# Rebalanced start-up loads, layer-boundary ordering and last-layer combine in the two-layer retention, pooling and MoE kernel

A Trainium2 kernel in raw Bass, reviewed for correctness before it was run.

## The reference

~~~python
import math
import jax, jax.numpy as jnp
from jax import lax
import numpy as np
D_MODEL = 1024
BATCH = 1
SEQ = 512
DEPTH = 2
RET_HEADS = 4
RET_QK_DIM = 128
RET_V_DIM = 256
RET_QK_W = RET_HEADS * RET_QK_DIM
RET_V_W = RET_HEADS * RET_V_DIM
RET_CHUNK = 128
ROPE_BASE = 10000.0
POOL_WINDOWS = (2, 4, 8, 16)
POOL_GROUPS = 4
POOL_GROUP_DIM = D_MODEL // 8
POOL_W = POOL_GROUPS * POOL_GROUP_DIM
N_BRANCH = 2
IN_W = 2 * RET_QK_W + 2 * RET_V_W + POOL_W + N_BRANCH * D_MODEL
IN_SPLITS = (RET_QK_W, 2 * RET_QK_W, 2 * RET_QK_W + RET_V_W, 2 * RET_QK_W + 2 * RET_V_W,
             2 * RET_QK_W + 2 * RET_V_W + POOL_W, 2 * RET_QK_W + 2 * RET_V_W + POOL_W + D_MODEL)
N_EXPERTS = 16
N_GROUPS = 4
EXPERTS_PER_GROUP = N_EXPERTS // N_GROUPS
TOP_K = 2
D_EXPERT = D_MODEL // 2
MOE_BLOCK = 256
EPS = 1e-6
kernel_name = "hybrid_retention_pool_grouped_moe_adaln"
def rmsnorm(x, g):
    xf = x.astype(jnp.float32)
    y = xf * lax.rsqrt(jnp.mean(xf * xf, axis=-1, keepdims=True) + EPS)
    return y.astype(x.dtype) * g
def modulate(h, shift, scale):
    return h * (1.0 + scale[:, None, :]) + shift[:, None, :]
def rotary(t, pos):
    d = t.shape[-1]
    freqs = ROPE_BASE ** (-jnp.arange(0, d, 2, dtype=jnp.float32) / d)
    ang = pos[:, None] * freqs[None, :]
    cos = jnp.cos(ang).astype(t.dtype)
    sin = jnp.sin(ang).astype(t.dtype)
    t1, t2 = t[..., : d // 2], t[..., d // 2:]
    return jnp.concatenate([t1 * cos - t2 * sin, t1 * sin + t2 * cos], axis=-1)
def retention_chunkwise(q, k, v):
    b, h, s, dk = q.shape
    dv = v.shape[-1]
    c = RET_CHUNK
    n = s // c
    dt = q.dtype
    log_gamma = jnp.log(1.0 - 2.0 ** (-5.0 - jnp.arange(h, dtype=jnp.float32)))
    idx = jnp.arange(c, dtype=jnp.float32)
    rel = idx[:, None] - idx[None, :]
    causal = rel >= 0
    decay_in = jnp.where(causal[None], jnp.exp(log_gamma[:, None, None] * jnp.where(causal, rel, 0.0)[None]), 0.0)
    xi = jnp.exp(log_gamma[:, None] * (idx[None, :] + 1.0))
    zeta = jnp.exp(log_gamma[:, None] * (c - 1.0 - idx[None, :]))
    gamma_c = jnp.exp(log_gamma * c).astype(dt)
    qc = q.reshape(b, h, n, c, dk)
    kc = k.reshape(b, h, n, c, dk)
    vc = v.reshape(b, h, n, c, dv)
    scores = jnp.einsum('bhncd,bhnmd->bhncm', qc, kc) * decay_in[None, :, None].astype(dt)
    y_inner = jnp.einsum('bhncm,bhnme->bhnce', scores, vc)
    kv = jnp.einsum('bhnmd,bhnme->nbhde', kc * zeta[None, :, None, :, None].astype(dt), vc)
    def step(state, kv_n):
        return state * gamma_c[None, :, None, None] + kv_n, state
    _, prev = lax.scan(step, jnp.zeros((b, h, dk, dv), dt), kv)
    y_cross = jnp.einsum('bhncd,nbhde->bhnce', qc * xi[None, :, None, :, None].astype(dt), prev)
    return (y_inner + y_cross).reshape(b, h, s, dv)
def head_norm(y):
    yf = y.astype(jnp.float32)
    return (yf * lax.rsqrt(jnp.mean(yf * yf, axis=-1, keepdims=True) + EPS)).astype(y.dtype)
def multiscale_pool(u, pool_w, pool_scale):
    b, s, _ = u.shape
    ug = u.reshape(b, s, POOL_GROUPS, POOL_GROUP_DIM)
    cs = jnp.cumsum(ug.astype(jnp.float32), axis=1)
    cs = jnp.pad(cs, ((0, 0), (1, 0), (0, 0), (0, 0)))
    t = jnp.arange(s)
    win = jnp.array(POOL_WINDOWS, dtype=jnp.int32)
    lo = jnp.maximum(t[:, None] + 1 - win[None, :], 0)
    gidx = jnp.arange(POOL_GROUPS)[None, :]
    window_sum = cs[:, 1:] - cs[:, lo, gidx]
    count = jnp.minimum(t[:, None] + 1, win[None, :]).astype(jnp.float32)
    mix = (window_sum / count[None, :, :, None] - ug.astype(jnp.float32)).astype(u.dtype)
    y = jnp.einsum('bsgc,gcd->bsgd', mix, pool_w).reshape(b, s, POOL_W)
    return y * pool_scale
def mixer(h, w_in, w_ret_o, pool_w, pool_scale, w_pool_o, w_out):
    b, s, _ = h.shape
    proj = h @ w_in
    q, k, v, g, u, a_ret, a_pool = jnp.split(proj, IN_SPLITS, axis=-1)
    def heads(t, d):
        return t.reshape(b, s, RET_HEADS, d).transpose(0, 2, 1, 3)
    pos = jnp.arange(s, dtype=jnp.float32)
    qh = rotary(heads(q, RET_QK_DIM), pos)
    kh = rotary(heads(k, RET_QK_DIM), pos) * (RET_QK_DIM ** -0.5)
    y = retention_chunkwise(qh, kh, heads(v, RET_V_DIM))
    y = head_norm(y).transpose(0, 2, 1, 3).reshape(b, s, RET_V_W)
    y_ret = (jax.nn.silu(g) * y) @ w_ret_o
    y_pool = multiscale_pool(u, pool_w, pool_scale) @ w_pool_o
    merged = jax.nn.sigmoid(a_ret) * y_ret + jax.nn.sigmoid(a_pool) * y_pool
    return merged @ w_out
def route(hf, w_router, b_router):
    t = hf.shape[0]
    logits = (hf @ w_router).astype(jnp.float32) + b_router.astype(jnp.float32)
    probs = jax.nn.softmax(logits, axis=-1)
    grouped = probs.reshape(t, N_GROUPS, EXPERTS_PER_GROUP)
    group_score = lax.top_k(grouped, TOP_K)[0].sum(-1)
    sel_group = jnp.argmax(group_score, axis=-1)
    in_group = jnp.take_along_axis(grouped, sel_group[:, None, None], axis=1)[:, 0]
    top_p, top_local = lax.top_k(in_group, TOP_K)
    expert_idx = sel_group[:, None] * EXPERTS_PER_GROUP + top_local
    weights = top_p / jnp.sum(top_p, axis=-1, keepdims=True)
    return expert_idx, weights
def moe(h, w_router, b_router, w_gate, w_up, w_down):
    b, s, d = h.shape
    t = b * s
    hf = h.reshape(t, d)
    expert_idx, weights = route(hf, w_router, b_router)
    a = t * TOP_K
    e_flat = expert_idx.reshape(a)
    tok_flat = jnp.arange(a, dtype=jnp.int32) // TOP_K
    w_flat = weights.reshape(a)
    order = jnp.argsort(e_flat)
    e_sorted = e_flat[order]
    counts = jnp.bincount(e_flat, length=N_EXPERTS)
    padded = ((counts + MOE_BLOCK - 1) // MOE_BLOCK) * MOE_BLOCK
    start = jnp.cumsum(counts) - counts
    pad_end = jnp.cumsum(padded)
    pad_start = pad_end - padded
    dest = pad_start[e_sorted] + (jnp.arange(a) - start[e_sorted])
    n_slots = a + N_EXPERTS * MOE_BLOCK
    n_blocks = n_slots // MOE_BLOCK
    slot_tok = jnp.zeros((n_slots,), jnp.int32).at[dest].set(tok_flat[order])
    slot_w = jnp.zeros((n_slots,), jnp.float32).at[dest].set(w_flat[order])
    block_e = jnp.minimum(jnp.searchsorted(pad_end, jnp.arange(n_blocks) * MOE_BLOCK, side='right'), N_EXPERTS - 1)
    xb = hf[slot_tok].reshape(n_blocks, MOE_BLOCK, d)
    def expert_block(args):
        xblk, e = args
        return (jax.nn.silu(xblk @ w_gate[e]) * (xblk @ w_up[e])) @ w_down[e]
    yb = lax.map(expert_block, (xb, block_e))
    y_slots = yb.reshape(n_slots, d) * slot_w[:, None].astype(yb.dtype)
    return jax.ops.segment_sum(y_slots, slot_tok, num_segments=t).reshape(b, s, d)
def setup_inputs(seed: int = 0) -> dict:
    key = jax.random.key(seed)
    ks = jax.random.split(key, 20)
    f32 = jnp.float32
    nrm = lambda k, shape, sc: jax.random.normal(k, shape, f32) * sc
    return {
        "x": nrm(ks[0], (BATCH, SEQ, D_MODEL), 1.0),
        "c": nrm(ks[1], (BATCH, D_MODEL), 1.0),
        "w_ada": nrm(ks[2], (DEPTH, D_MODEL, 6 * D_MODEL), 0.5 * D_MODEL ** -0.5),
        "b_ada": nrm(ks[3], (DEPTH, 6 * D_MODEL), 0.02),
        "norm1_g": 1.0 + nrm(ks[4], (DEPTH, D_MODEL), 0.02),
        "norm2_g": 1.0 + nrm(ks[5], (DEPTH, D_MODEL), 0.02),
        "w_in": nrm(ks[6], (DEPTH, D_MODEL, IN_W), D_MODEL ** -0.5),
        "w_ret_o": nrm(ks[7], (DEPTH, RET_V_W, D_MODEL), RET_V_W ** -0.5),
        "pool_w": nrm(ks[8], (DEPTH, POOL_GROUPS, POOL_GROUP_DIM, POOL_GROUP_DIM), POOL_GROUP_DIM ** -0.5),
        "pool_scale": 1.0 + nrm(ks[9], (DEPTH, POOL_W), 0.1),
        "w_pool_o": nrm(ks[10], (DEPTH, POOL_W, D_MODEL), POOL_W ** -0.5),
        "w_out": nrm(ks[11], (DEPTH, D_MODEL, D_MODEL), D_MODEL ** -0.5),
        "w_router": nrm(ks[12], (D_MODEL, N_EXPERTS), D_MODEL ** -0.5),
        "b_router": nrm(ks[13], (N_EXPERTS,), 0.01),
        "w_e_gate": nrm(ks[14], (DEPTH, N_EXPERTS, D_MODEL, D_EXPERT), D_MODEL ** -0.5),
        "w_e_up": nrm(ks[15], (DEPTH, N_EXPERTS, D_MODEL, D_EXPERT), D_MODEL ** -0.5),
        "w_e_down": nrm(ks[16], (DEPTH, N_EXPERTS, D_EXPERT, D_MODEL), D_EXPERT ** -0.5),
        "final_g": 1.0 + nrm(ks[17], (D_MODEL,), 0.02),
    }
def reference(x, c, w_ada, b_ada, norm1_g, norm2_g, w_in, w_ret_o, pool_w, pool_scale, w_pool_o, w_out,
              w_router, b_router, w_e_gate, w_e_up, w_e_down, final_g):
    cond = jax.nn.silu(c)
    for l in range(DEPTH):
        mod = cond @ w_ada[l] + b_ada[l]
        sh1, sc1, g1, sh2, sc2, g2 = jnp.split(mod, 6, axis=-1)
        h = modulate(rmsnorm(x, norm1_g[l]), sh1, sc1)
        x = x + g1[:, None, :] * mixer(h, w_in[l], w_ret_o[l], pool_w[l], pool_scale[l], w_pool_o[l], w_out[l])
        h = modulate(rmsnorm(x, norm2_g[l]), sh2, sc2)
        x = x + g2[:, None, :] * moe(h, w_router, b_router, w_e_gate[l], w_e_up[l], w_e_down[l])
    return rmsnorm(x, final_g)
_drawn_inputs = setup_inputs
def setup_inputs(seed=0):
    import zlib
    import numpy as np
    out = dict(_drawn_inputs(seed))
    spreads = {}
    factors = {}
    for name, (base, spread) in spreads.items():
        noise = np.random.default_rng([zlib.crc32(name.encode()), seed]).standard_normal(out[name].shape)
        drawn = base * np.exp(spread * noise) if base else spread * noise
        out[name] = __import__('jax').numpy.asarray(drawn.astype(out[name].dtype))
    for name, factor in factors.items():
        out[name] = (out[name] * factor).astype(out[name].dtype)
    return out
~~~

## The kernel before

This version passed the check below.

Parts that the change does not touch are left out, as marked.

~~~python
from contextlib import ExitStack
import numpy as np
import concourse.bass as bass
from concourse import mybir
F32 = mybir.dt.float32
F32R = mybir.dt.float32r
I32 = mybir.dt.int32
ALU = mybir.AluOpType
ACT = mybir.ActivationFunctionType
AX = mybir.AxisListType.X
P = 128
D = 1024
T = 512
DEPTH = 2
NT = T // P
HEADS = 4
DK = 128
DV = 256
WINDOWS = (2, 4, 8, 16)
NE = 16
NG = 4
EPS = 1e-6
CAP = 128
LEVELS = T // CAP
XG_SLOTS = 4
NOV = 2 * T // CAP - 1
GROUPS = [("q", 4), ("k", 4), ("v0", 4), ("v1", 4), ("u", 4), ("g0", 4), ("g1", 4), ("ap0", 4), ("ar0", 4),
          ("P0", 2), ("R0", 4), ("ap1", 4), ("P1", 2), ("ar1", 4), ("R1", 4), ("O0", 4), ("O1", 4)]
NAMES = [g for g, _ in GROUPS]
W_IN_COLUMN = {"q": 0, "k": 1, "v0": 2, "v1": 3, "g0": 4, "g1": 5, "u": 6, "ar0": 7, "ar1": 8, "ap0": 9, "ap1": 10}
FIRST = {g: sum(n for _, n in GROUPS[:i]) for i, (g, _) in enumerate(GROUPS)}
LAST = {g: FIRST[g] + n - 1 for g, n in GROUPS}
NGROUP = len(GROUPS)
MIX = sum(n for _, n in GROUPS)
EXP = 12
PROD = MIX + EXP * NE
NADA = 12
ADA_PIECES = 4
RAW_SLOTS = 8
W_SLOTS = 4
PRE = 4 * ADA_PIECES
RAW_MIX = MIX + NADA * ADA_PIECES
RAW = RAW_MIX + EXP * NE
PIECES = PRE + DEPTH * RAW
AHEAD = 8
LANDS = 16 * (RAW - AHEAD) // RAW_SLOTS
# ... lines 47 to 49 left out
ADA_GROUPS = [g for g, (name, n) in enumerate(GROUPS) if n == ADA_PIECES and name[0] not in "qO"]
ADA_AFTER = {g + 1: a for a, g in enumerate(ADA_GROUPS)}
# ... lines 52 to 61 left out
STREAM = layer_stream()
RAW_OF_W = {s[1]: r for r, s in enumerate(STREAM) if s[0] == "w"}
RAW_OF_ADA = {s[1:]: r for r, s in enumerate(STREAM) if s[0] == "ada"}
ORDER = [["u", "q", "k", "v0", "v1"] + NAMES[5:]] + [NAMES] * (DEPTH - 1)
PLACE = [{name: g for g, name in enumerate(names)} for names in ORDER]
HEADS_AFTER = 4
# ... lines 68 to 74 left out
UNUSED = {PRE + (DEPTH - 1) * RAW + r for (a, j), r in RAW_OF_ADA.items() if a >= columns(DEPTH - 1)}
STORES = [sum(len(range(p, columns(i), 2)) for i in range(DEPTH)) for p in range(2)]
UNIT_LIST = [("h1", 8), ("q", 4), ("k", 4), ("y", 8), ("pw", 4), ("h2", 8)]
UNITS = dict(UNIT_LIST)
UNIT0 = {name: sum(n for _, n in UNIT_LIST[:i]) for i, (name, _) in enumerate(UNIT_LIST)}
NUNIT = sum(UNITS.values())
SPLIT_LIST = [u for u in UNIT_LIST if u[0] not in ("q", "k", "h2")]
Y_UNITS = {"ap0": {2: (0, 1), 3: (2, 3)}, "ar0": {0: (4, 5), 1: (6, 7)}}
PW_UNITS = {2: (0, 1), 3: (2, 3)}
Y_AT = {("ap0", 2, 0): 0, ("ap0", 2, 2): 1, ("ap0", 3, 0): 2, ("ap0", 3, 2): 3,
        ("ar0", 0, 1): 4, ("ar0", 0, 3): 5, ("ar0", 1, 1): 6, ("ar0", 1, 2): 7}
PW_AT = {("ar0", 2, 0): 0, ("ar0", 2, 2): 1, ("ar0", 3, 0): 2, ("ar0", 3, 1): 3}
SPLIT0 = {name: sum(n for _, n in SPLIT_LIST[:i]) for i, (name, _) in enumerate(SPLIT_LIST)}
NSPLIT = sum(n for _, n in SPLIT_LIST)
CONST_WIDTH = [("ident", P), ("causal", P), ("before", P), ("ones", P), ("iota", P), ("early", 64),
# ... lines 90 to 92 left out
CONST_AT = {}
NCONST = 0
# ... lines 95 to 97 left out
RING_FROM, RING_TO = RAW_SLOTS + AHEAD, EXP * NE - W_SLOTS - 2
RING = (4, 5, 6, 7, 2, 3, 0, 1)
RING_END = (2, 3, 4, 5, 2, 3)
LEAD = [W_SLOTS, W_SLOTS + 1] + [W_SLOTS + 2] * (NE - 2) + [0]
EARLY = 2
# ... lines 103 to 108 left out
FIRST_W = 4
GAMMA = [1.0 - 2.0 ** (-5.0 - h) for h in range(HEADS)]
GAMMA_C = [g ** P for g in GAMMA]
def constants():
# ... lines 113 to 121 left out
    put("iota", np.tile(i, (P, 1)))
    early = [1.0 / np.minimum(np.arange(16) + 1.0, w) for w in WINDOWS]
    put("early", np.tile(np.stack(early), (P, 1, 1)))
# ... lines 125 to 128 left out
    put("rev16", np.tile(16 - np.arange(16), (P, 1)))
    put("rev4", np.tile(4 - np.arange(4), (P, 1)))
    put("ecap", np.tile(CAP * np.arange(16), (P, 1)))
    put("blockid", np.tile(np.arange(NOV), (P, 1)))
    put("eid", np.tile(np.arange(16), (P, 1)))
# ... lines 134 to 142 left out
def build(nc, w, x_in, c_in, consts, rotary, ada_rows, pool_w, pool_scale, final_g, out):
    mod = nc.dram_tensor("mod_rows", (DEPTH * NADA, 512), F32, kind="Internal").ap()
    x_state = nc.dram_tensor("x_state", (P, NT * D), F32, kind="Internal").ap()
    h_rows = nc.dram_tensor("h_rows", (2 * T, D), F32, kind="Internal").ap()
    y_rows = nc.dram_tensor("y_rows", (2 * T, D), F32, kind="Internal").ap()
    h_tiles = h_rows.rearrange("(j t p) d -> t p j d", j=2, t=NT)
    y_tiles = y_rows.rearrange("(j t p) d -> t p j d", j=2, t=NT)
    with ExitStack() as ctx:
        def sem(name):
            return ctx.enter_context(nc.semaphore(name))
# ... lines 153 to 169 left out
        A = region(32)
# ... lines 171 to 196 left out
        B = region(16)
# ... lines 198 to 203 left out
        C = region(16)
# ... lines 205 to 305 left out
        ps = ctx.enter_context(nc.psum_tensor("ps", [P, 8, 512], F32))
# ... lines 307 to 424 left out
        OV_STEPS = 22
        STORED = (32 + 16 * (NE // 2), 32 + 16 * (NE // 2 - 1))
        PAIR_DMAS = (16, 16, 16, 32)
        ADD_BANK = [(0, 2, 6, 6)] * (DEPTH - 1) + [(0, 2, 6, 2)]
        PAIRS_AT = W_SLOTS
# ... lines 430 to 436 left out
        def _(sp):
            def load(piece, s, used):
# ... lines 439 to 443 left out
                source = l * RAW + PRE + stored_piece(l, r)
                sp.dma_start(raw[:, s], w[bass.ds(source, 1)].rearrange("o p n -> (o p) n")).then_inc(landed[s], 16)
            def first_load(piece, s):
                sp.dma_start(raw[:, s], w[bass.ds(piece, 1)].rearrange("o p n -> (o p) n")).then_inc(landed[s], 16)
            def column_half_load(a, j, part, semaphore):
                cols = slice(256 * part, 256 * part + 256)
# ... lines 450 to 452 left out
            def first_w_load(q):
                sp.dma_start(first_w[:, q], w[bass.ds(PRE + stored_piece(0, q), 1)].rearrange("o p n -> (o p) n")
                             ).then_inc(first_w_landed[q], 16)
            def x_load(t):
                sp.dma_start(x[:, t], x_in[:, t * D:(t + 1) * D]).then_inc(x_landed[t], 16)
            def pairs_load(l):
                for p in range(2):
                    sp.wait_ge(row_stored[p], (l + 1) * STORED[p])
                sp.wait_ge(w_used, w_done(l, MIX + RING_TO - 7))
                for t in range(2):
                    sp.dma_start(pair_early[t][:], y_tiles[t]).then_inc(pair_in[t], 16)
                sp.dma_start(pair_2[:], y_tiles[2]).then_inc(pair_in[2], 16)
                for j in range(2):
                    sp.dma_start(pair_3[j][:], y_tiles[3][:, j]).then_inc(pair_in[3], 16)
            def first_q_load(j):
                sp.wait_ge(first_used, 3)
                sp.sem_inc(landed[W_SLOTS + j], 16)
                first_load(PRE + stored_piece(0, W_SLOTS + j), W_SLOTS + j)
            for t in range(NT):
                x_load(t)
            for j in range(ADA_PIECES):
                column_half_load(2, j, 0, left_landed[j])
            first_w_load(0)
            for j in range(ADA_PIECES):
                column_half_load(2, j, 1, landed[j])
            first_w_load(1)
            for j in range(ADA_PIECES):
                first_load(ADA_PIECES * 3 + j, ADA_PIECES + j)
            first_w_load(2)
            first_w_load(3)
            sp.wait_ge(first_used, 2)
            for j in range(ADA_PIECES):
                first_load(j, j)
            first_q_load(0)
            first_q_load(1)
            for j in range(ADA_PIECES):
                sp.wait_ge(column_used, j + 1)
                first_load(ADA_PIECES + j, j)
            first_q_load(2)
            first_q_load(3)
            sp.wait_ge(column_used, 2 * ADA_PIECES)
            for l in range(DEPTH):
                for r in range(0 if l else RAW_SLOTS, RAW_MIX + RAW_SLOTS):
# ... lines 496 to 528 left out
            return (w_lo, w_lo_more)[ring_slot(p) // W_SLOTS][:, ring_slot(p) % W_SLOTS]
        def pieces_during(e):
            return iter(range(LEAD[e], EXP + LEAD[e + 1]))
        def expert_piece(e, n):
            r = e * EXP + n
            return ahead[:, r - RAW_SLOTS] if RAW_SLOTS <= r < RAW_SLOTS + AHEAD else raw[:, r % RAW_SLOTS]
        def stream_piece(l, q, r):
            return first_w[:, q] if l == 0 and q < FIRST_W else raw[:, r % RAW_SLOTS]
        @block.scalar
        def _(act):
            act.sem_inc(state_ready, 3)
            act.dma_start(cond_raw[:], c_in).then_inc(c_landed, 16)
            act.wait_ge(c_landed, 16)
            act.activation(cond[:], cond_raw[:], ACT.Sigmoid).then_inc(cond_sig, 1)
            act.dma_start(first_rows[:], ada_rows[0:4].rearrange("a (i p) -> (a i) p", p=P)).then_inc(first_rows_landed, 16)
            act.activation(spare[:], cond_raw[:, 0:1], ACT.Sqrt, scale=0.0)
            act.wait_ge(consts_landed, 16)
            act.activation(ones_r[:], k("ones"), ACT.Copy).then_inc(ones_ready, 1)
            def hi(l, q, r):
                if l == 0 and q < FIRST_W:
                    act.wait_ge(first_w_landed[q], 16)
                else:
                    act.wait_ge(landed[r % RAW_SLOTS], land_value(l, r))
                act.wait_ge(w_used, l * PROD + (q + 1))
                act.activation(w_hi[:, q % W_SLOTS], stream_piece(l, q, r), ACT.Copy).then_inc(w_hi_ready, 1)
            def early_high(l, q):
                r = RAW_OF_W[q]
                act.wait_ge(landed[r % RAW_SLOTS], land_value(l, r))
                act.wait_ge(w_used, l * PROD + (q + 1) - W_SLOTS - 2)
                act.activation(w_hi[:, q % W_SLOTS], raw[:, r % RAW_SLOTS], ACT.Copy).then_inc(early_hi, 1)
            def row_deviations(t):
                act.activation(squares[:], x[:, t], ACT.Square, accum_out=x_ss[:, t:t + 1])
                act.drain()
                deviation(t)
            def deviation(t):
                act.activation(x_std[:, t:t + 1], x_ss[:, t:t + 1], ACT.Sqrt, bias=k("eps"),
                               scale=1.0 / D).then_inc(x_std_ready, 1)
            def first_half_squares(t):
# ... lines 567 to 576 left out
            def x_copy(l, t, halves=(0, 1)):
                for j in halves:
                    n = 2 * t + j
                    act.wait_ge(unit_ready, unit_value(l, "h2", n))
                    act.activation(hT[:, 4 * j:4 * j + 4, t * P:(t + 1) * P],
                                   ps[:, 4 + (UNIT0["h2"] + n) % 2].rearrange("p (a b) -> p a b", a=4),
                                   ACT.Copy).then_inc(unit_free, 1)
            def last_parts_copy(l):
                act.wait_ge(parts_ready, l * 2 + 2)
                act.activation(lg_parts[:, 3 * P:T], ps[:, 1, 0:P], ACT.Copy).then_inc(parts_copied, 1)
            def unit_hi_half(l, name, n, dst, scale=1.0):
                act.wait_ge(unit_ready, unit_value(l, name, n))
                bank = 4 + (UNIT0[name] + n) % 2
                act.activation(dst, ps[:, bank].rearrange("p (a b) -> p a b", a=4) if len(dst.shape) == 3 else ps[:, bank],
                               ACT.Copy, scale=scale).then_inc(unit_hi, 1)
            def norm_hi(l, name, t):
                for j in range(2):
                    unit_hi_half(l, name, 2 * t + j, hT_hi[:, 4 * j:4 * j + 4, t * P:(t + 1) * P])
            def retention_head(l, h):
                for n in range(3):
                    i = 3 * h + n
                    act.wait_ge(kv_used, l * 12 + (i + 1 + 2))
                    act.activation(state[:, n], kv_sum[:, n], ACT.Copy, scale=GAMMA_C[h]).then_inc(state_ready, 1)
                for n in range(NT):
                    act.wait_ge(y_read, l * 16 + (4 * h + n + 1 + 2))
# ... lines 602 to 615 left out
            def read_group(l, g):
                name = ORDER[l][g]
                for t in range(NT):
# ... lines 619 to 628 left out
                    elif name == "u":
                        if t == 0 and l:
                            act.wait_ge(x_saved, l * 16)
                        acc_wait(l, g, t)
                        act.activation(u[:, t], ps[:, t], ACT.Copy).then_inc(acc_free, 1)
                    elif name in ("g0", "g1"):
                        acc_wait(l, g, t)
# ... lines 636 to 661 left out
            def copy_rows(l, name, t):
                g = PLACE[l][name]
                acc_wait(l, g, t)
                dst = (q_rot if name == "q" else k_rot)[:, t]
                act.activation(dst, ps[:, t], ACT.Copy).then_inc(acc_free, 1)
            def merged_high(l, b):
                act.wait_ge(merged_add, l * 8 + (b + 1))
                act.activation(hT_hi[:, b], merged[:, b // 4, b % 4], ACT.Copy).then_inc(merged_hi, 1)
            def during(l, name, j):
                if name == "q" and l:
                    copy_rows(l, "q", j)
                elif name in ("v0", "v1"):
                    which, dst = ("q", qT) if name == "v0" else ("k", kT)
                    act.wait_ge(unit_ready, unit_value(l, which, j))
                    act.activation(dst[:, :, j * P:(j + 1) * P],
                                   ps[:, 4 + (UNIT0[which] + j) % 2].rearrange("p (a b) -> p a b", a=HEADS),
                                   ACT.Copy).then_inc(unit_free, 1)
                elif name in Y_UNITS and j in Y_UNITS[name]:
                    act.wait_ge(mix_ready, l + 1)
# ... lines 681 to 689 left out
            def expert(l, e):
                E = l * NE + e
# ... lines 692 to 694 left out
                def hi_e(n):
# ... lines 696 to 704 left out
                    else:
                        act.wait_ge(w_used, w_done(l, MIX + before))
                    act.activation(ring_hi(r), expert_piece(e, n), ACT.Copy).then_inc(w_hi_ready, 1)
                def sig(half):
                    act.wait_ge(w_used, q0 + (MIX + 4 * half + 4 + W_SLOTS))
                    act.activation(tmp[:, half, 0:256], ps[:, half, 0:256], ACT.Silu).then_inc(act_sig, 1)
                def hidT(half):
                    act.wait_ge(hidT_ready, E * 2 + (half + 1))
                    act.activation(hidT_hi[:, 256 * half:256 * half + 256], ps[:, 6 + half, 0:256],
                                   ACT.Copy).then_inc(hidT_hi_ready, 1)
                pieces = pieces_during(e)
                if last:
# ... lines 717 to 732 left out
                    act.wait_ge(hot_last_turned, l + 1)
                    act.activation(slot_last[:], ps[:, 4].rearrange("p (a b) -> p a b", a=NT), ACT.Copy).then_inc(slot_last_ready, 1)
                else:
                    hi_e(next(pieces))
# ... lines 737 to 751 left out
            def gathered_hi(E, slot):
                for j in range(2):
                    act.wait_ge(xgT_ready, E * 2 + (j + 1 + 2))
                    act.activation(xgT_hi[:, slot, 512 * j:512 * j + 512], ps[:, 4 + j], ACT.Copy).then_inc(xgT_hi_ready, 1)
            def first_hi(kb):
                act.wait_ge(first_cols_ready, (1, 1, 2, 2, 3, 3, 3, 3)[kb])
                unit_hi_half(0, "h1", kb, hT_hi[:, kb], scale=first_cols[:, 2 + kb // 4, kb % 4:kb % 4 + 1])
            def first_scaled(kb):
                act.wait_ge(first_lo, kb + 1)
                act.activation(scaled[:, kb], ps[:, 4 + (UNIT0["h1"] + kb) % 2], ACT.Copy,
                               scale=first_cols[:, 2 + kb // 4, kb % 4:kb % 4 + 1]).then_inc(unit_free, 1)
            def first_pair(kb):
                first_hi(kb)
                first_hi(kb + 1)
                first_scaled(kb)
                first_scaled(kb + 1)
            def shifted_high(kb):
                act.wait_ge(first_cols_ready, 4 + kb // 4)
                act.wait_ge(w_used, w_done(0, kb // 2))
                act.activation(hT_hi[:, kb], scaled[:, kb], ACT.Identity,
                               bias=first_cols[:, kb // 4, kb % 4:kb % 4 + 1]).then_inc(shifted_hi, 1)
            def first_deviation(t):
                act.wait_ge(x_landed[t], 16)
                row_deviations(t)
            for t in range(NT):
                first_deviation(t)
            hi(0, 0, RAW_OF_W[0])
            first_pair(0)
            act.activation(before_r[:], k("before"), ACT.Copy)
            hi(0, 1, RAW_OF_W[1])
            first_pair(2)
            hi(0, 2, RAW_OF_W[2])
            hi(0, 3, RAW_OF_W[3])
            first_pair(4)
            first_pair(6)
            hi(0, 4, RAW_OF_W[4])
# ... lines 788 to 857 left out
        def _(v):
# ... lines 859 to 927 left out
            def column_products(j, slot, turn, acc):
# ... lines 929 to 939 left out
                if j == ADA_PIECES - 1:
                    last.then_inc(column_summed, 1)
            def inverse_deviation(before, t):
                v.wait_ge(x_std_ready, before + (t + 1))
                v.reciprocal(x_rs[:, t:t + 1], x_std[:, t:t + 1])
                v.drain()
# ... lines 946 to 948 left out
            def first_low(kb):
                v.wait_ge(unit_hi, SPLIT0["h1"] + kb + 1)
                v.scalar_tensor_tensor(hT_lo[:, kb], ps[:, 4 + (UNIT0["h1"] + kb) % 2],
                                       first_cols[:, 2 + kb // 4, kb % 4:kb % 4 + 1], hT_hi[:, kb],
# ... lines 953 to 957 left out
            def norm_tile(l, which, name, t):
# ... lines 959 to 966 left out
                v.tensor_tensor(h[:, 0:D], h[:, 0:D], shift_row[:], ALU.add).then_inc(h_ready, 1)
            def norm_lo(l, name, t):
                for j in range(2):
                    unit_lo_half(l, name, 2 * t + j, hT_hi, hT_lo, t, j)
# ... lines 971 to 1008 left out
            def read_output(l, half, t):
                if half == 0 and t % 2 == 0:
                    v.wait_ge(x_back[t // 2], l * 16 + 16)
                if half == 0 and t == 0:
                    v.wait_ge(gate_landed, l * 32 + 16)
                acc_wait(l, NGROUP - 2 + half, t)
                cols = slice(512 * half, 512 * half + 512)
# ... lines 1016 to 1329 left out
            def expert(l, e):
                E = l * NE + e
# ... lines 1332 to 1342 left out
                    v.wait_ge(act_sig, E * 2 + (half + 1))
                    v.tensor_tensor(hid[:, 256 * half:256 * half + 256], tmp[:, half, 0:256], ps[:, half, 256:512],
                                    ALU.mult).then_inc(hid_ready, 1)
                def hidT(half):
                    v.wait_ge(hidT_hi_ready, E * 2 + (half + 1))
                    cols = slice(256 * half, 256 * half + 256)
                    v.tensor_tensor(hidT_lo[:, cols], ps[:, 6 + half, 0:256], hidT_hi[:, cols],
                                    ALU.subtract).then_inc(hidT_lo_ready, 1)
                def rows_ready(before):
                    v.wait_ge(w_used, l * PROD + (MIX + EXP * before + EXP + W_SLOTS))
                    v.wait_ge(row_stored[before % 2], l * STORED[before % 2] + (before // 2) * 16 + 32)
                def rows_out(before):
                    rows_ready(before)
                    v.tensor_tensor(y_out[:, before % 2].rearrange("p (h n) -> p h n", h=2), ps[:, 2:4],
                                    gate_row[:].rearrange("p (h n) -> p h n", h=2), ALU.mult).then_inc(y_copied, 1)
                def last_rows_out():
                    rows_ready(NE - 1)
                    for half in range(2):
                        cols = slice(512 * half, 512 * half + 512)
                        v.tensor_tensor(y_out[:, (NE - 1) % 2, cols], ps[:, 2 + half], gate_row[:, cols],
                                        ALU.mult).then_inc(y_copied if half else z_half, 1)
                pieces = pieces_during(e)
                if last:
                    rows_out(e - 1)
                    lo_e(next(pieces))
# ... lines 1368 to 1370 left out
                    lo_e(next(pieces))
                    hidT(0)
                    if l < DEPTH - 1:
                        for q in range(EARLY):
                            early_low(l + 1, q)
                    lo_e(next(pieces))
                    lo_e(next(pieces))
                    hidden(1)
                    lo_e(next(pieces))
                    hidT(1)
                    if l < DEPTH - 1:
                        v.drain().then_inc(raw_used, EARLY)
                    combine(l, 0, [0])
                    last_rows_out()
                    combine(l, 0, [1])
                else:
                    lo_e(next(pieces))
                    lo_e(next(pieces))
                    if e == 0:
                        row_numbers(l)
                    if e:
                        rows_out(e - 1)
                    hidden(0)
                    lo_e(next(pieces))
                    lo_e(next(pieces))
                    hidT(0)
                    lo_e(next(pieces))
# ... lines 1398 to 1414 left out
            def weighted_pair(t, weights, parts=(0, 1)):
                for j in parts:
                    v.scalar_tensor_tensor(x[:, t], pair(t, j), weights[:, 4 * j + t:4 * j + t + 1], x[:, t], ALU.mult, ALU.add)
                    v.drain()
            def combine(l, t, parts=(0, 1)):
                v.wait_ge(pair_in[t], (l + 1) * PAIR_DMAS[t])
                weighted_pair(t, w_early, parts)
            def last_add(l, t):
                v.wait_ge(last_added, l * NT + (t + 1))
                v.tensor_tensor(x[:, t].rearrange("p (h n) -> p h n", h=2), ps[:, ADD_BANK[l][t]:ADD_BANK[l][t] + 2],
# ... lines 1425 to 1436 left out
            for l in range(DEPTH):
                if l == 0:
# ... lines 1439 to 1469 left out
                    shifted_low(3)
                    for j in range(1, ADA_PIECES):
                        column_products(j, j, 3, 0)
                    lo(0, 6, RAW_OF_W[6])
                    first_shift(5, 1)
                    shifted_low(4)
                    shifted_low(5)
                    lo(0, 7, RAW_OF_W[7])
                    shifted_low(6)
                    shifted_low(7)
                    v.drain()
                    v.sem_inc(x_final, NT)
                else:
                    combine(l - 1, 1, [0])
                    last_add(l - 1, 0)
                    combine(l - 1, 1, [1])
                    norm_tile(l, 0, "h1", 0)
                    last_add(l - 1, 1)
                    lo(l, 2, RAW_OF_W[2])
                    norm_lo(l, "h1", 0)
                    lo(l, 3, RAW_OF_W[3])
                    norm_tile(l, 0, "h1", 1)
                    last_add(l - 1, 2)
                    norm_lo(l, "h1", 1)
                    combine(l - 1, 3, [0])
                    norm_tile(l, 0, "h1", 2)
                    combine(l - 1, 3, [1])
                    norm_lo(l, "h1", 2)
                    last_add(l - 1, 3)
                    norm_tile(l, 0, "h1", 3)
                    norm_lo(l, "h1", 3)
                for q in range(0 if l else W_SLOTS, LAST["O0"] + 1):
                    g, j = piece_at(q)
                    during(l, ORDER[l][g], j)
                    ada_pieces(l, q)
                    if LAST[NAMES[g]] == q:
                        read_group(l, g)
                        if NAMES[g] == "O0":
                            for t in range(NT):
                                read_output(l, 0, t)
                            v.wait_ge(router_shift, l + 1)
                            v.tensor_tensor(lg_bias[:], ps[:, 6, 80:96], k("br"), ALU.add)
                        misc(l, g)
                    lo(l, q + W_SLOTS, RAW_OF_W[q + W_SLOTS])
                for t in range(NT):
                    read_output(l, 1, t)
                    if t < NT - 1:
                        norm_tile(l, 1, "h2", t)
                v.wait_ge(parts_ready, l * 2 + 1)
                v.tensor_copy(lg_parts[:, 0:3 * P], ps[:, 7, 0:3 * P]).then_inc(early_parts_copied, 1)
                route_tokens(l)
                v.wait_ge(gate_landed, l * 32 + 32)
                for e in range(NE):
                    if e == NE - 1:
                        before, count = overflow_blocks(v, l)
                    expert(l, e)
                with v.If(count > 0):
                    overflow_tables(l)
                    v.wait_ge(w_used, l * PROD + (PROD + W_SLOTS))
                    for t in range(NT):
                        v.wait_ge(pair_in[t], (l + 1) * PAIR_DMAS[t])
                    apart(v)
                    with v.Fori(0, count) as slot:
                        b = slot + before
                        for j in range(2):
                            for t in range(NT):
# ... lines 1536 to 1581 left out
        def _(pe):
# ... lines 1583 to 1635 left out
                            m = Y_AT[(name, j, t)]
                            half, tile = divmod(m, NT)
                            pe.wait_ge(gated, l * 8 + (m + 1 + 2))
                            transposes(l, "y", m, y[:, tile, 512 * half:512 * half + 512])
                        if (name, j, t) in PW_AT:
                            m = PW_AT[(name, j, t)]
                            pe.wait_ge(pw_landed, l * 32 + 32)
                            pe.wait_ge(mix_ready, l + 1)
                            pe.matmul(unit(l, "pw", m), pw[:, m], mixT[:, m], start=True, stop=True).then_inc(unit_ready, 1)
                        product(l, g, j, t)
            def group_tile(l, g, t):
                for j in range(GROUPS[g][1]):
                    if g == 0 and t == 1 and j == 3:
                        norm_transposes(l, t + 1)
                    if g == NGROUP - 1 and t >= 1 and j == 2:
                        x_transposes(l, t - 1)
                    if g == NGROUP - 1 and t == NT - 1 and j == 3:
                        x_transposes(l, t, [0])
                    product(l, g, j, t)
            def unit(l, name, n):
                pe.wait_ge(unit_free, l * NUNIT + (UNIT0[name] + n + 1))
                return ps[:, 4 + (UNIT0[name] + n) % 2]
            def units_done(l, name):
                n = UNITS[name]
                pe.wait_ge(unit_free, l * NUNIT + (UNIT0[name] + n + 2))
# ... lines 1661 to 1665 left out
            def first_transposes(kb):
                bank = unit(0, "h1", kb)
                if kb >= 2:
                    pe.wait_ge(first_lo, kb - 1)
# ... lines 1670 to 1678 left out
            def column_turned(acc, n):
# ... lines 1680 to 1683 left out
                one.then_inc(first_sum, 1)
            def norm_transposes(l, t):
                pe.wait_ge(h_ready, l * 8 + (t + 1))
                for j in range(2):
# ... lines 1688 to 1790 left out
            def last_rows(l, t):
# ... lines 1792 to 1801 left out
                one.then_inc(last_added, 1)
            def last_rows_pairs(l):
                pe.wait_ge(pair_in[2], (l + 1) * PAIR_DMAS[2])
                pair_matmuls(0)
                pair_matmuls(1)
            def pair_matmuls(j):
                for half in range(2):
                    pe.matmul(ps[:, ADD_BANK[0][2] + half], diag_w[:, j], pair_2[:, j, 512 * half:512 * half + 512],
# ... lines 1810 to 1825 left out
            def expert(l, e):
                E = l * NE + e
# ... lines 1828 to 1880 left out
            def first_columns(part):
                for c in range(8):
                    j, i = divmod(c, 2)
                    if i == 0:
                        if part:
                            pe.wait_ge(landed[j], 16)
                        else:
                            pe.wait_ge(left_landed[j], 16)
                    quadrant = slice(32 * (c % 4), 32 * (c % 4) + 32)
                    mm = pe.matmul(ps[quadrant, 6, 256 * part:256 * part + 256], cond_wide[:, c],
                                   raw[:, j, 512 * i + 256 * part:512 * i + 256 * part + 256], start=c < 4, stop=c >= 4)
                mm.then_inc(first_used, 1)
            def first_second_scale():
                for c in range(8):
                    j, i = divmod(c, 2)
                    if i == 0:
                        pe.wait_ge(landed[ADA_PIECES + j], 16)
                    if c == 0:
                        pe.wait_ge(first_part_ready, 2)
# ... lines 1900 to 1903 left out
            def first_fold(part):
# ... lines 1905 to 1909 left out
                one.then_inc(first_sum, 1)
            pe.wait_ge(consts_landed, 16)
            pe.wait_ge(first_rows_landed, 16)
            pe.transpose(ps[:, 7, 128:160], first_rows[:], ident[0:32, 0:32]).then_inc(first_turned_ready, 1)
            pe.wait_ge(cond_ready, 1)
            first_columns(0)
            pe.wait_ge(ones_ready, 1)
            keep_busy(2)
            first_fold(0)
# ... lines 1919 to 1942 left out
            for l in range(DEPTH):
                pe.wait_ge(y_copied, l * NE + 1)
                if l:
                    last_rows_pairs(l - 1)
                    norm_transposes(l, 0)
                    last_rows(l - 1, 2)
                    for t in range(NT):
                        pe.wait_ge(unit_free, unit_value(l, "h1", 2 * t + 1) + 2)
                        group_tile(l, 0, t)
                        if t == 0:
                            norm_transposes(l, 1)
                            last_rows(l - 1, 3)
                        if t == 2:
                            norm_transposes(l, 3)
                for g in range(1, NGROUP - 1):
                    if ORDER[l][g] == "ap1":
                        pe.wait_ge(norm_pack_landed, l * 16 + 16)
                        pe.transpose(ps[:, 6, 96:112], norm_pack[:], ident[0:16, 0:16]).then_inc(norm_cols_ready, 1)
                    if NAMES[g] == "O0":
                        pe.wait_ge(router_scaled, l + 1)
                        pe.matmul(ps[:, 6, 80:96], k("ones"), wr_shift[:, 0:NE], start=True, stop=True).then_inc(router_shift, 1)
                    group(l, g)
                    misc(l, g)
                for t in range(NT):
                    group_tile(l, NGROUP - 1, t)
                pe.wait_ge(ada_row_ready, l * NADA + columns(l))
# ... lines 1969 to 2018 left out
                                pe.wait_ge(ov_step, b * OV_STEPS + 17)
                            pe.wait_ge(ov_w, b * (16 * EXP) + (16 * n + 16))
                            for i in range(2):
                                piece = o_w[:, 512 * i:512 * i + 512]
                                if n < 8:
                                    mm = pe.matmul(ps[:, n // 4], o_xT[:, 2 * (n % 4) + i], piece,
                                                   start=n % 4 == 0 and i == 0, stop=n % 4 == 3 and i == 1)
                                else:
                                    mm = pe.matmul(ps[:, 2 + i], o_hidT[:, n - 8], piece, start=n == 8, stop=n == 11)
                            mm.then_inc(ov_step, 1)
                        pe.wait_ge(ov_pair, b * 80 + 80)
                pe.nop()
                last_rows(l, 0)
                last_rows(l, 1)
                if l == DEPTH - 1:
                    last_rows_pairs(l)
                    pe.wait_ge(x_settled, 1)
                    for half in range(2):
                        pe.matmul(ps[:, ADD_BANK[l][2] + half], ident, x[:, 2, 512 * half:512 * half + 512], start=False, stop=False)
                    last_rows(l, 2)
                    last_rows(l, 3)
        @block.gpsimd
        def _(pool):
            pool.dma_start(const[:], consts).then_inc(consts_landed, 16)
            def add_load(a_all):
                src = ada_rows[bass.ds(4 + a_all, 1)].rearrange("o (a i n) -> (o i) a n", a=2, i=4)
                pool.dma_start(ada_add[0:P:32], src).then_inc(ada_add_landed, 16)
            def mod_store(a_all, parity):
                pool.wait_ge(ada_row_ready, a_all + 1)
                apart(pool)
                pool.dma_start(mod[bass.ds(a_all, 1)].rearrange("o (i n) -> (o i) n", i=4), ada_row[0:P:32]
                               ).then_inc(mod_stored[parity], 16)
            def broadcast_rows(dst, first, semaphore):
                src = mod[bass.ds(first, 2)].rearrange("a n -> (a n)").unsqueeze(0).broadcast_to([P, D])
                pool.dma_start(dst[:], src).then_inc(semaphore, 16)
            def gather(l, e):
                pool.indirect_dma_start(xg[e % XG_SLOTS][:], None, h_rows, bass.IndirectOffsetOnAxis(ap=idx[:, e:e + 1], axis=0),
                                        bounds_check=2 * T - 1, oob_is_err=False).then_inc(gathered[e % XG_SLOTS], 16)
            def expert(l, e):
                E = l * NE + e
# ... lines 2059 to 2069 left out
            for l in range(DEPTH):
# ... lines 2071 to 2074 left out
                else:
                    pool.wait_ge(acc_ready, 2)
                pool.dma_start(pw[:].rearrange("p g d -> p (g d)"), pool_w[bass.ds(l, 1)].rearrange("o p n -> (o p) n")).then_inc(pw_landed, 16)
                pool.dma_start(pscale[:], pool_scale[bass.ds(l, 1)].rearrange("o p n -> (o p) n")).then_inc(pw_landed, 16)
                pool.wait_ge(unit_ready, unit_value(l, "h1", 7))
                apart(pool)
                pool.dma_start(rope[:].rearrange("p a t d -> p (a t d)"), rotary).then_inc(rope_landed, 16)
# ... lines 2082 to 2101 left out
                for half in range(2):
                    pool.wait_ge(merged_ready, l * 8 + (4 * half + 4))
                    apart(pool)
                    pool.dma_start(x[:, 2 * half:2 * half + 2].rearrange("p t d -> p (t d)"),
                                   (x_state if l else x_in)[:, half * 2 * D:(half + 1) * 2 * D]).then_inc(x_back[half], 16)
                for t in range(NT):
                    pool.wait_ge(h_ready, l * 8 + (4 + t + 1))
# ... lines 2109 to 2199 left out
def kernel(x, c, w_ada, b_ada, norm1_g, norm2_g, w_in, w_ret_o, pool_w, pool_scale, w_pool_o, w_out,
# ... lines 2201 to 2234 left out
    args = [nc.dram_tensor(name, a.shape, mybir.dt.from_np(a.dtype), kind="ExternalInput").ap()
            for name, a in arrays.items()]
    out = nc.dram_tensor("out", (T, D), F32, kind="ExternalOutput").ap()
# ... lines 2238 to 2241 left out
~~~

## The change

The change shortens three stretches where engines wait on one another. At start-up the ScalarE queue issues half of the activation and first modulation loads, and row squares begin before the constants have landed. At the layer boundary, VectorE and TensorE reorder normalisation, transposes and residual adds so that tile 0's split and tile 3's transposes come earlier. In the last layer the first pair matmul moves ahead of the last-expert rows, and the wait for the second gate row moves to its first use.

~~~diff
--- before.py
+++ after.py
@@ -467,11 +467,11 @@
             def first_q_load(j):
                 sp.wait_ge(first_used, 3)
                 sp.sem_inc(landed[W_SLOTS + j], 16)
                 first_load(PRE + stored_piece(0, W_SLOTS + j), W_SLOTS + j)
-            for t in range(NT):
+            for t in range(0, NT, 2):
                 x_load(t)
-            for j in range(ADA_PIECES):
+            for j in range(0, ADA_PIECES, 2):
                 column_half_load(2, j, 0, left_landed[j])
             first_w_load(0)
             for j in range(ADA_PIECES):
                 column_half_load(2, j, 1, landed[j])
@@ -537,14 +537,18 @@
         @block.scalar
         def _(act):
             act.sem_inc(state_ready, 3)
             act.dma_start(cond_raw[:], c_in).then_inc(c_landed, 16)
+            for t in range(1, NT, 2):
+                act.dma_start(x[:, t], x_in[:, t * D:(t + 1) * D]).then_inc(x_landed[t], 16)
+            for j in range(1, ADA_PIECES, 2):
+                act.dma_start(raw[:, j].rearrange("p (i n) -> p i n", i=2)[:, :, 0:256],
+                              w[bass.ds(ADA_PIECES * 2 + j, 1)].rearrange("o p (i n) -> (o p) i n", i=2)[:, :, 0:256]
+                              ).then_inc(left_landed[j], 16)
             act.wait_ge(c_landed, 16)
             act.activation(cond[:], cond_raw[:], ACT.Sigmoid).then_inc(cond_sig, 1)
             act.dma_start(first_rows[:], ada_rows[0:4].rearrange("a (i p) -> (a i) p", p=P)).then_inc(first_rows_landed, 16)
             act.activation(spare[:], cond_raw[:, 0:1], ACT.Sqrt, scale=0.0)
-            act.wait_ge(consts_landed, 16)
-            act.activation(ones_r[:], k("ones"), ACT.Copy).then_inc(ones_ready, 1)
             def hi(l, q, r):
                 if l == 0 and q < FIRST_W:
                     act.wait_ge(first_w_landed[q], 16)
                 else:
@@ -771,9 +775,15 @@
                 act.activation(hT_hi[:, kb], scaled[:, kb], ACT.Identity,
                                bias=first_cols[:, kb // 4, kb % 4:kb % 4 + 1]).then_inc(shifted_hi, 1)
             def first_deviation(t):
                 act.wait_ge(x_landed[t], 16)
-                row_deviations(t)
+                act.activation(squares[:], x[:, t], ACT.Square, accum_out=x_ss[:, t:t + 1])
+                act.drain()
+                if t == 0:
+                    act.wait_ge(consts_landed, 16)
+                deviation(t)
+                if t == 0:
+                    act.activation(ones_r[:], k("ones"), ACT.Copy).then_inc(ones_ready, 1)
             for t in range(NT):
                 first_deviation(t)
             hi(0, 0, RAW_OF_W[0])
             first_pair(0)
@@ -1351,8 +1361,10 @@
                 def rows_ready(before):
                     v.wait_ge(w_used, l * PROD + (MIX + EXP * before + EXP + W_SLOTS))
                     v.wait_ge(row_stored[before % 2], l * STORED[before % 2] + (before // 2) * 16 + 32)
                 def rows_out(before):
+                    if before == 0:
+                        v.wait_ge(gate_landed, l * 32 + 32)
                     rows_ready(before)
                     v.tensor_tensor(y_out[:, before % 2].rearrange("p (h n) -> p h n", h=2), ps[:, 2:4],
                                     gate_row[:].rearrange("p (h n) -> p h n", h=2), ALU.mult).then_inc(y_copied, 1)
                 def last_rows_out():
@@ -1379,11 +1391,10 @@
                     lo_e(next(pieces))
                     hidT(1)
                     if l < DEPTH - 1:
                         v.drain().then_inc(raw_used, EARLY)
-                    combine(l, 0, [0])
+                    combine(l, 0)
                     last_rows_out()
-                    combine(l, 0, [1])
                 else:
                     lo_e(next(pieces))
                     lo_e(next(pieces))
                     if e == 0:
@@ -1484,19 +1495,19 @@
                     last_add(l - 1, 0)
                     combine(l - 1, 1, [1])
                     norm_tile(l, 0, "h1", 0)
                     last_add(l - 1, 1)
+                    norm_lo(l, "h1", 0)
                     lo(l, 2, RAW_OF_W[2])
-                    norm_lo(l, "h1", 0)
                     lo(l, 3, RAW_OF_W[3])
                     norm_tile(l, 0, "h1", 1)
                     last_add(l - 1, 2)
+                    combine(l - 1, 3, [0])
                     norm_lo(l, "h1", 1)
-                    combine(l - 1, 3, [0])
                     norm_tile(l, 0, "h1", 2)
                     combine(l - 1, 3, [1])
+                    last_add(l - 1, 3)
                     norm_lo(l, "h1", 2)
-                    last_add(l - 1, 3)
                     norm_tile(l, 0, "h1", 3)
                     norm_lo(l, "h1", 3)
                 for q in range(0 if l else W_SLOTS, LAST["O0"] + 1):
                     g, j = piece_at(q)
@@ -1517,9 +1528,8 @@
                         norm_tile(l, 1, "h2", t)
                 v.wait_ge(parts_ready, l * 2 + 1)
                 v.tensor_copy(lg_parts[:, 0:3 * P], ps[:, 7, 0:3 * P]).then_inc(early_parts_copied, 1)
                 route_tokens(l)
-                v.wait_ge(gate_landed, l * 32 + 32)
                 for e in range(NE):
                     if e == NE - 1:
                         before, count = overflow_blocks(v, l)
                     expert(l, e)
@@ -1644,9 +1654,9 @@
                             pe.matmul(unit(l, "pw", m), pw[:, m], mixT[:, m], start=True, stop=True).then_inc(unit_ready, 1)
                         product(l, g, j, t)
             def group_tile(l, g, t):
                 for j in range(GROUPS[g][1]):
-                    if g == 0 and t == 1 and j == 3:
+                    if g == 0 and t in (1, 2) and j == 3:
                         norm_transposes(l, t + 1)
                     if g == NGROUP - 1 and t >= 1 and j == 2:
                         x_transposes(l, t - 1)
                     if g == NGROUP - 1 and t == NT - 1 and j == 3:
@@ -1951,10 +1961,8 @@
                         group_tile(l, 0, t)
                         if t == 0:
                             norm_transposes(l, 1)
                             last_rows(l - 1, 3)
-                        if t == 2:
-                            norm_transposes(l, 3)
                 for g in range(1, NGROUP - 1):
                     if ORDER[l][g] == "ap1":
                         pe.wait_ge(norm_pack_landed, l * 16 + 16)
                         pe.transpose(ps[:, 6, 96:112], norm_pack[:], ident[0:16, 0:16]).then_inc(norm_cols_ready, 1)
@@ -2027,12 +2035,15 @@
                                     mm = pe.matmul(ps[:, 2 + i], o_hidT[:, n - 8], piece, start=n == 8, stop=n == 11)
                             mm.then_inc(ov_step, 1)
                         pe.wait_ge(ov_pair, b * 80 + 80)
                 pe.nop()
+                if l == DEPTH - 1:
+                    pe.wait_ge(pair_in[2], (l + 1) * PAIR_DMAS[2])
+                    pair_matmuls(0)
                 last_rows(l, 0)
                 last_rows(l, 1)
                 if l == DEPTH - 1:
-                    last_rows_pairs(l)
+                    pair_matmuls(1)
                     pe.wait_ge(x_settled, 1)
                     for half in range(2):
                         pe.matmul(ps[:, ADD_BANK[l][2] + half], ident, x[:, 2, 512 * half:512 * half + 512], start=False, stop=False)
                     last_rows(l, 2)
~~~

## The check

The check is the build for the chip, then a run in the instruction-level simulator with its race detector on. The run must end, and the outputs must be finite and agree with the reference within bounds. The ways it can end:

A. it passes
B. a data race: two accesses to the same memory (SBUF, PSUM or DRAM) that nothing orders, a PSUM bank conflict among them
C. a semaphore race: a wait that different increments can meet, or an increment or clear that is not ordered with a wait and can change what the wait sees
D. deadlock or hang: instructions wait on each other for ever, whether the build finds the cycle, the simulator stops, or the run times out
E. NaN or inf turns up in an output or on the way
F. wrong values: finite, but they differ from the reference by more than the check allows
G. a read of memory that was never written or still holds another tile's data, or an access out of bounds
H. the build refuses the kernel: no space, an operand or instruction that the hardware rules do not allow, or a check of the builder such as low-precision accumulation
I. the chip stops the program with an error

## The review, before the run

**Start-up loads.** SP now issues x tiles 0 and 2 and left halves 0 and 2; ScalarE issues 1 and 3 of each. Every tile and half keeps its own semaphore (`x_landed[t]`, `left_landed[j]`) and still receives exactly 16. The new ScalarE copies write columns 0:256 and 512:768 of `raw[:, j]`. The SP right halves write the other columns, so the two are disjoint. The reload `first_load(j, j)` sits behind `first_used >= 2`. TensorE reaches that only after waiting on `left_landed[j]` and `landed[j]` for all four j, so the cross-queue write is ordered.

**Constants on ScalarE.** The first constant operands are `k("eps")` in `deviation(0)` and `k("ones")`. Both now follow `if t == 0: act.wait_ge(consts_landed, 16)`, and the Square before it reads only x. The drain between `accum_out` and the Sqrt remains. `ones_ready` comes later, but it depends only on the loads of `c_in`, x tile 0 and the constants. TensorE's `pe.wait_ge(ones_ready, 1)` therefore closes no cycle.

**Gate row.** The wait for `l * 32 + 32` moves into `rows_out` with `before == 0`, which runs in expert 1. No visible line of expert 0 reads `gate_row` on VectorE; its first reader there is `rows_out(0)`. Later readers follow in program order.

**`combine(l, 0)` before `last_rows_out`.** `pair_in[0]` needs `STORED = (160, 144)`. That is the initial 32 plus eight even experts, and 32 plus seven odd ones, so expert 15's rows are not needed. The first half already waited here, so the second half adds no new wait.

**Layer boundary on VectorE.**
- `norm_lo(0)` needs units 0 and 1, which TensorE transposes before `last_rows(0, 2)`. It does not need `lo(2)` or `lo(3)`.
- TensorE's tile 0 products need `lo(2)` and `lo(3)`. Both still precede any VectorE wait on a later TensorE step.
- `last_add(l - 1, 2)` waits for `last_rows(0, 2)`, which precedes group 0.
- `last_add(l - 1, 3)` waits for `last_rows(0, 3)`, issued after tile 0 and `norm_transposes(l, 1)`. It does not need `norm_lo(2)`.
- Tiles 2 and 3 share banks 6 and 7, and `last_add(2)` still comes first.
- Banks 0 to 3 are drained by `last_add(0)` and `last_add(1)` before `norm_lo(0)`, which releases group tile 0.
- `weighted_pair` ends each part with a drain, so `combine(3, [1])` followed by `last_add(3)` is a safe read-after-write on `x[:, 3]`.

**`norm_transposes(l, 3)` inside group tile 2.** Units 6 and 7 need units 4 and 5 freed, which the tile 2 wait `unit_value(l, "h1", 5) + 2` already covers. `h_ready` for tile 3 follows `last_add(3)`, `norm_lo(2)` and the tile 3 deviation. None of these needs the delayed fourth product. The visible ScalarE q copies sit in `during`, which belongs to the piece loop rather than the boundary. Layer 0 cannot be using `group_tile` for group 0, because the old code would already have waited for an `h_ready` that never comes.

**Last-layer pair matmul.** This place deserves the least trust. `pair_matmuls(0)` now opens banks 6 and 7 before `last_rows`, so it loses that call's waits.
- Those banks last held `hidT` of expert 15. ScalarE reads them, then VectorE under `hidT_hi_ready`. TensorE's down products use `hidT_lo`, so they must follow both reads.
- `pair_2` is covered by the moved wait of `2 * 16`.
- `diag_w`'s writer is not shown. Any VectorE write before `hidT(1)` is ordered by the same chain. The VectorE code visible after it, `combine` and `last_rows_out`, does not write `diag_w`.
- Between the two pair matmuls, tiles 0 and 1 write banks 0 to 3 only. By the Trainium skill's PSUM page, a first matmul clears written-bits only in its own bank, so the open accumulation survives.
- The overflow path ends with `pe.wait_ge(ov_pair, b * 80 + 80)` ahead of this code.

**Numerics.** The VectorE updates to each x tile keep their relative order. The order of accumulation inside banks 6 and 7 is also unchanged.

Chances: A 86, B 6, C 1, D 3, E 0.5, F 1.5, G 1, H 0.5, I 0.5.

Forecast: A

## The result

The version passed the check. It also gave the right result on a Trainium2 chip.

## Which parts matter

Each of these was run through the same check:

- the change without its part at lines 471 to 541 (from `for t in range(NT):`) of the kernel before: passed the check
- the change without its part at lines 545 to 775 (from `act.wait_ge(consts_landed, 16)`) of the kernel before: passed the check
- the change without its part at lines 1355 to 1385 (from `rows_ready(before)`) of the kernel before: passed the check

## Why

The full change passed with the race detector on. Three parts were also left out one at a time, and each of those versions passed.

**Start-up loads.** SP keeps tiles and left halves 0 and 2, and ScalarE takes 1 and 3. Each slot has its own semaphore, `x_landed[t]` or `left_landed[j]`, and gets exactly 16. ScalarE's left halves and SP's right halves write different columns of `raw[:, j]`. The reload `first_load(j, j)` waits for `first_used` to reach 2, which TensorE raises only after waiting on both halves of all four slots. If the two strides overlapped, one slot would get 32, and either copy could release its reader (not run).

**Constants.** `deviation(0)` is the first ScalarE reader of `const`, and `act.wait_ge(consts_landed, 16)` stands just before it. The Square ahead of it reads only `x`. `ones_r` follows the same wait.

**Gate row.** In the full version the wait sits in `rows_out` under `before == 0`, which runs in expert 1. Read by its line range, the run without lines 1355 to 1385 lacks this new wait and also lacks the old one, which the change deletes after `route_tokens(l)`. It still passed. Either a line left out orders the gate-row load before its first read, or the check did not flag the gap. The evidence does not say which, so the new wait is not shown to be what keeps the check clean.

**`combine(l, 0)` before `last_rows_out`.** `pairs_load` waits for `STORED`, which is 160 and 144 per layer: 32 plus eight even experts, and 32 plus seven odd ones. Expert 15's rows are not counted. Expert 14's rows come from `rows_out(e - 1)`, earlier in the last expert's branch. No wait shown points forward.

**Layer boundary.** `last_add(l - 1, 3)` now precedes `norm_lo(l, "h1", 2)` on VectorE. It waits for `last_rows(l - 1, 3)`, which TensorE issues after group tile 0 and `norm_transposes(l, 1)`. Neither needs tile 2's low part. `last_add(l - 1, 2)` still comes first, which matters because `ADD_BANK[0]` gives tiles 2 and 3 the same banks.

The transposes for tile 3 now sit inside group tile 2, before its fourth product. At that point TensorE has already waited for units 4 and 5 to be freed, and VectorE's normalised tile 3, its fourth, needs none of that product. Had the condition been `t in (1, 2, 3)`, tile 3 would ask for `h_ready` at `l * 8 + 5`. That is the first h2 tile, which VectorE makes only after later groups, so TensorE would stand still (not run).

**Last-layer pair matmul.** `pair_matmuls(0)` now precedes `last_rows(l, 0)`, and the wait on `pair_in[2]` for 32 moved with it. Tiles 0 and 1 use banks 0 to 3 and the pair uses 6 and 7. By the Trainium skill's PSUM page, a first matmul clears written-bits only in its own bank, so the open sum survives. The order of additions inside banks 6 and 7 is unchanged. Leaving the wait behind would let TensorE read `pair_2` with no visible line ordering it after the load (not run).

**Not settled.** The boundary order, the moved transposes and the last-layer matmul were never left out separately. What frees banks 6 and 7 and who writes `diag_w` lie in lines left out; the pass shows them clean only as a whole. Whether the overflow branch ran, with `count > 0`, is not shown.

## On a chip

The version also gave the right result on a Trainium2 chip, so the timing of that run exposed no fault. One good run does not cover every DMA timing or every input, and the overflow branch depends on the data. This rests on the reported chip run and on the `v.If(count > 0)` in the code.

## The review in hindsight

The forecast was right. The deciding steps were the counts: `STORED` as 160 and 144, which exclude expert 15, and the trace of `last_add(l - 1, 3)` back to TensorE steps that do not need `norm_lo(2)`. The bank check for the split pair matmul also held.

One step was weaker than it read. It is "because the old code would already have waited for an `h_ready` that never comes." GpSimd waits for `l * 8 + (4 + t + 1)`, which reaches 8 in layer 0. Half of each layer's counts stand for h1, so layer 0 must supply its first four in some line left out. A better ground is that the visible `group_tile(l, 0, t)` call stands under `if l:`.

The gate-row step was sound: the moved wait stands ahead of the first visible read. The run without lines 1355 to 1385, read by its range, has no such wait and passed, so the runs do not show that the wait is needed: the check passes with it and without it.

The claim that the down products "must follow both reads" of banks 6 and 7 was an inference about lines left out. The review was fair to name that place as least trusted.

## What to carry to other kernels

When a wait or a step moves, trace each thing it waits for back to its issue point on the other engine, and check that nothing there depends on the step now placed later. Recount the threshold with real numbers, as with 160 and 144 here. When a first matmul is moved ahead of others, list the banks written before its group closes, because on trn2 written-bits are cleared per bank and quadrant. When a version with a part left out passes, check which waits it really lacks before crediting a moved wait with the safety.
